# A change to a kernel

A Trainium2 kernel in Tile for eight cores. Each change is traced through the code before it is run; then its result is given, and at the end why.

## The inputs

From the reference program:

~~~python
D_MODEL = 2048
BATCH = 1
SEQ = 128
DEPTH = 1
DEC_BATCH = 1
DEC_SEQ = 512
PAST_LEN = 256
GRID_W = 64
N_HEADS_A = 8
HEAD_K = 128
HEAD_V = 128
WIDTH_A = N_HEADS_A * HEAD_V
N_GROUPS_B = 8
GROUP_C = 128
WIDTH_B = N_GROUPS_B * GROUP_C
MIX_WIDTH = WIDTH_A + WIDTH_B
SGU_CHUNK = 128
DELTA_CHUNK = 64
SHORT_CONV = 5
FFN_CONV = 3
D_FF = 5632
N_MOD = 6
EPS = 1e-6
QK_WIDTH = N_HEADS_A * HEAD_K
QKV_WIDTH = 2 * QK_WIDTH + WIDTH_A
IN_OFFSETS = (QKV_WIDTH, QKV_WIDTH + WIDTH_A, QKV_WIDTH + WIDTH_A + 2 * N_HEADS_A,
              QKV_WIDTH + WIDTH_A + 4 * N_HEADS_A, QKV_WIDTH + WIDTH_A + 4 * N_HEADS_A + WIDTH_B)
P_IN = QKV_WIDTH + WIDTH_A + 4 * N_HEADS_A + 2 * WIDTH_B
kernel_name = "hybrid_gdn_gmlp_flow_step"
_first_inputs = setup_float32
_narrow_inputs = setup_float32
~~~

The reference program's inputs, by name, type and shape, before any split over the cores:

~~~text
x_prompt: bfloat16 [1, 128, 2048]
x_sample: bfloat16 [1, 512, 2048]
state_fwd: bfloat16 [1, 1, 8, 128, 128]
state_bwd: bfloat16 [1, 1, 8, 128, 128]
c: bfloat16 [1, 2048]
c_ctx: bfloat16 [2048]
w_ada: bfloat16 [1, 2048, 12288]
b_ada: bfloat16 [1, 12288]
norm1_w: bfloat16 [1, 2048]
w_in: bfloat16 [1, 2048, 6176]
conv_a_w: bfloat16 [1, 1, 5, 3072]
a_log: bfloat16 [1, 2, 8]
dt_bias: bfloat16 [1, 2, 8]
gdn_norm_w: bfloat16 [1, 128]
sgu_norm_w: bfloat16 [1, 1024]
sgu_w: bfloat16 [1, 8, 128, 128]
sgu_b: bfloat16 [1, 8, 128]
w_out: bfloat16 [1, 2048, 2048]
norm2_w: bfloat16 [1, 2048]
w_up: bfloat16 [1, 2048, 11264]
ffn_conv_w: bfloat16 [1, 3, 3, 11264]
ffn_conv_b: bfloat16 [1, 11264]
w_down: bfloat16 [1, 5632, 2048]
final_norm_w: bfloat16 [2048]
~~~

## The kernel

This version passes the check below. Parts that the changes do not touch are left out, as marked.

~~~python
from collections import deque
import ml_dtypes
import numpy as np
import concourse.bass as bass
from concourse import mybir
F32 = mybir.dt.float32
BF = mybir.dt.bfloat16
A = mybir.AluOpType
AF = mybir.ActivationFunctionType
AX = mybir.AxisListType.X
SP = {mybir.EngineType.SP}
ALLC = ("core_a", "core_b", "hbm")
GROUPS = [list(range(8))]
D = 2048
KT = 16
EPS = 1e-6
FF = 704
LEVELS = (1, 2, 4, 8, 16, 32, 64)
def input_shard_spec():
    return {
        "c": (None, ALLC),
        "c_ctx": (ALLC,),
# ... lines 23 to 60 left out
def kernel(tc, ins, outs):
    nc = tc.nc
    te, ve, se, po, sy = nc.tensor, nc.vector, nc.scalar, nc.gpsimd, nc.sync
    def exchange(out, src, stream=None, **pat):
        with tc.collective(replica_groups=GROUPS, shared_outs=[out], sems=1, stream=stream) as cc:
            (recv,) = cc.sems
            inc = cc.remote_dma_broadcast_einops(out, src, remote_sem=recv, **pat)
            cc.wait_inc(recv, inc, acquire=[out])
    def gather(out, src, pattern="R p f -> S p R f", stream=None):
        exchange(out, src, stream, repeat=pattern)
    def alltoall(out, src, pattern="R p S f -> S p R f", stream=None):
        exchange(out, src, stream, rearrange=pattern)
    pid = nc.partition_id()
# ... lines 74 to 82 left out
    def at(kb, shape, dt, name, bufs=1):
        return bg.tile(shape, dt, name=name, offset=int(kb * 1024), bufs=bufs)
    def bank(tag="f", dt=F32):
        return psp.tile([128, 512 if dt == F32 else 1024], dt, name="ps_" + tag, tag=tag)
    ca = per.tile([128, 256], BF, name="ca")
    sy.dma_start(out=ca[:], in_=ca_d[:, :])
    ident, ones = ca[:, 0:128], ca[:, 128:256]
    stA, stB, stC, stD = (per.tile([128, 128], BF, name="st" + n) for n in "ABCD")
    for st_ in (stB, stA, stD, stC):
        ve.memset(st_[:], 0.0)
    def rows(ap):
        return ap.rearrange("(a p) -> a p", p=128)
# ... lines 95 to 105 left out
    wab = per.tile([128, KT, 32], BF, name="wab")
    NCB = 256 + 512 + 7 * 128
    cb = per.tile([128, NCB], BF, name="cb")
# ... lines 109 to 111 left out
    adb = per.tile([128, 2, 2], BF, name="adb")
    wq = at(20, [128, 3, KT, 128], BF, "wq")
    wt = at(36, [128, 2, KT, 128], BF, "wt")
    wu = at(32, [128, KT, 128], BF, "wu")
    st0 = per.tile([128, 2, 128], BF, name="st0")
    sguw = per.tile([128, 128], BF, name="sguw")
    sgub = per.tile([1, 128], BF, name="sgub")
    snw = per.tile([128, 128], BF, name="snw")
    xo = per.tile([128, 5, 256], BF, name="xo")
    ada2 = [at(56 + 8 * q, [128, 2, 2048], BF, f"ada2_{q}") for q in range(4)]
    wo = at(100, [128, KT, 256], BF, "wo")
    def load_x(i):
        sy.dma_start(out=xt[i][:], in_=ins["x_prompt"][0] if i == 0 else ins["x_sample"][0, (i - 1) * 128 : i * 128, :])
    def load_w(dst, col):
        sy.dma_start(out=dst, in_=w_in[:, :, bass.ds(col + pid * 128, 128)])
    mhalf = per.tile([128, 1], F32, name="mhalf")
    po.memset(mhalf[:], -0.5)
    epst = per.tile([128, 1], F32, name="epst")
    po.memset(epst[:], EPS)
    def rsqrt(out, src):
        return po.tensor_tensor(out, src, mhalf[0 : out.shape[0], :].to_broadcast([out.shape[0], out.shape[-1]]), op=A.pow)
    def rsqrt_act(out, src, scale):
        return se.activation(out, src, AF.Abs_reciprocal_sqrt, scale=scale, bias=epst[0 : out.shape[0], :])
# ... lines 135 to 142 left out
    csil = per.tile([128, 2, 2], BF, name="csil")
# ... lines 144 to 146 left out
    colA = per.tile([128, 128], F32, name="colA")
    mods = per.tile([128, 96, 2], F32, name="mods")
    def ada_mm(wtile, lo, n, pm):
        for t in range(n):
            for k in range(2):
                te.matmul(
                    pm[:, (lo + t) * 2 : (lo + t) * 2 + 2],
                    lhsT=wtile[:, k, t * 128 : (t + 1) * 128],
                    rhs=csil[:, k, :],
                    start=k == 0,
                    stop=k == 1,
                )
    def mod_sum(lo, n, rec):
        o = mods[:, lo : lo + n].rearrange("p t v -> p (t v)")
        ve.tensor_reduce(o, rec.rearrange("p r f -> p f r"), axis=AX, op=A.add)
        ve.tensor_tensor(
            mods[:, lo : lo + n],
            mods[:, lo : lo + n],
            colA[:, lo : lo + n].unsqueeze(2).to_broadcast([128, n, 2]),
            op=A.add,
        )
    ssx = per.tile([128, 6], F32, name="ssx")
    rsx = per.tile([128, 6], F32, name="rsx")
    hT = at(0, [128, KT, 640], BF, "hT")
    hflat = hT[:].rearrange("p k t -> p (k t)")
    def ss_act(i, a, b, c):
        se.activation(hflat[:, i * D + a : i * D + b], xt[i][:, a:b], AF.Square, accum_out=ssx[:, c : c + 1])
    def ss_dve(i, a, b, c):
        ve.scalar_tensor_tensor(
            hflat[:, i * D + a : i * D + b], xt[i][:, a:b], 1.0, xt[i][:, a:b], A.mult, A.mult, accum_out=ssx[:, c : c + 1]
        )
    def rstd_x(i):
        ve.tensor_scalar(rsx[:, i : i + 1], ssx[:, i : i + 1], 1.0 / D, EPS, A.mult, A.add)
        rsqrt(rsx[:, i : i + 1], rsx[:, i : i + 1])
    def scale_x(i):
        ve.tensor_scalar(xt[i][:], xt[i][:], rsx[:, i : i + 1], None, A.mult)
    first = per.tile([1, 1], BF, name="first")
    first_f = per.tile([1, 1], F32, name="first_f")
    a1 = per.tile([128, 16, 2], F32, name="a1")
# ... lines 186 to 272 left out
    CH = (0, 1, 4, 2, 3)
    GR = ((0, 1), (1, 3), (3, 5))
# ... lines 275 to 278 left out
    ZT = []
    for g, (lo, hi) in enumerate(GR):
# ... lines 281 to 285 left out
        for m in LEVELS:
            w_ = 2 * n * (128 + m)
            zz.append(zall[:, o : o + w_].rearrange("p (q f) -> p q f", q=2 * n))
            o += w_
        ZT.append(zz)
    XX = at(47.5, [128, 5, 2, 256], BF, "XX")
    po.tensor_copy(
        XX[:].rearrange("p c d (s f) -> p (c d s) f", s=2), ident.unsqueeze(1).to_broadcast([128, 20, 128])
    )
    def small(name, dt=F32, shape=(128, 5, 2)):
        return per.tile(list(shape), dt, name=name)
    zm = per.tile([128, 7, 2, 128], BF, name="zm")
    wabs = per.tile([128, KT, 4], BF, name="wabs")
    abt = per.tile([128, 5, 4], F32, name="abt")
    spt, sneg, srel, glog, beta, ebe, lnb = (
        small(n) for n in ("spt", "sneg", "srel", "glog", "beta", "ebe", "lnb")
    )
    ealog = small("ealog", shape=(128, 2))
    ghl = small("ghl", BF, (128, 2, 5, 2))
    gc, ngc, kdx, egl, egc, beg = (small(n) for n in ("gc", "ngc", "kdx", "egl", "egc", "beg"))
    E = per.tile([128, 5, 4, 128], BF, name="E")
    colB = per.tile([128, 16], F32, name="colB")
    gnw = per.tile([128, 1], F32, name="gnw")
    dconv = at(139.875, [128, 15, 128], BF, "dconv")
    kq = at(146.5, [128, 5, 256], BF, "kq")
    kn = at(128, [128, 5, 128], BF, "kn")
    qn = at(129.25, [128, 5, 128], BF, "qn")
    vb = at(130.5, [128, 5, 2, 128], BF, "vb")
    kbg = at(133, [128, 5, 2, 128], BF, "kbg")
    kqT = at(52.5, [128, 5, 256], BF, "kqT")
    vv = at(151.5, [128, 5, 128], BF, "vv")
    ssq, rqk = small("ssq"), small("rqk")
    ja = per.tile([128, 128], BF, name="ja")
    jk = per.tile([128, 128], BF, name="jk")
    colC = per.tile([128, 110], F32, name="colC")
    i32 = per.tile([128, 32], BF, name="i32")
    m2 = per.tile([128, 128], F32, name="m2")
    mo = per.tile([128, 4, 2, 2], F32, name="mo")
    a2 = per.tile([128, 2, 2], F32, name="a2")
    sg = per.tile([128, 5, 128], BF, name="sg")
    gsv = at(149, [128, 5, 128], BF, "gsv")
    uT = at(150.25, [128, 640], BF, "uT")
    sst = per.tile([128, 5], F32, name="sst")
    rsv = per.tile([128, 5], F32, name="rsv")
    ssr = per.tile([128, 8, 5], F32, name="ssr")
    swT = per.tile([128, 128], BF, name="swT")
    obT = per.tile([128, 640], BF, name="obT")
    svn = at(152.75, [128, 5, 128], BF, "svn")
    idf = per.tile([128, 128], F32, name="idf")
    sso = per.tile([128, 5], F32, name="sso")
    rso = per.tile([128, 5], F32, name="rso")
    oaS = [per.tile([128, n], BF, name=f"oaS{q}") for q, n in enumerate((128, 256, 256))]
    og = per.tile([128, 5, 128], BF, name="og")
    Sb = per.tile([128, 2, 4, 128], BF, name="Sb")
    sto = per.tile([128, 2, 128], BF, name="sto")
    xoT = at(42.25, [128, 2, 640], BF, "xoT")
    nth = [0]
    def scratch():
        nth[0] += 1
        return at(44 + nth[0] % 3, [128, 256], F32, f"th{nth[0]}")
    def silu2(dst, src, n):
        for a in range(0, n, 256):
            b = min(n, a + 256)
            th = scratch()
            se.activation(th[:, 0 : b - a], src[:, a:b], AF.Tanh, scale=0.5)
            ve.scalar_tensor_tensor(dst[:, a:b], th[:, 0 : b - a], 1.0, src[:, a:b], A.add, A.mult)
    fills = deque()
    def fill(n):
        while n > 0 and fills:
            fills.popleft()()
            n -= 1
    def fill_project(w, evac_s, evac_p):
        box = {}
        def sample(k):
            if k == 0:
                box["s"] = bank("f")
            for kk in (k, k + 1):
                te.matmul(
                    box["s"][:], lhsT=w[:, kk, :], rhs=hT[:, kk, 128:640], start=kk == 0, stop=kk == KT - 1
                )
            if k == KT - 2:
                evac_s(box["s"][:])
        def prompt(k):
            if k == 0:
                box["p"] = bank("f")
            for kk in range(k, k + 8):
                te.matmul(
                    box["p"][:, 0:128], lhsT=w[:, kk, :], rhs=hT[:, kk, 0:128], start=kk == 0, stop=kk == KT - 1
                )
            if k == KT - 8:
                evac_p(box["p"][:, 0:128])
        fills.extend([lambda k=k: sample(k) for k in range(0, KT, 2)])
        fills.extend([lambda k=k: prompt(k) for k in range(0, KT, 8)])
    def fill_tokmajor(w, evac):
        box = {}
        def piece(i, k):
            if k == 0 and i in (1, 0):
                box[i == 0] = bank("f")
            p = box[i == 0]
            o = p[:, 0:128] if i == 0 else p[:, (i - 1) * 128 : i * 128]
            for kk in range(k, k + 8):
                te.matmul(
                    o, lhsT=hT[:, kk, i * 128 : (i + 1) * 128], rhs=w[:, kk, :], start=kk == 0, stop=kk == KT - 1
                )
            if k == 8 and i == 4:
                evac(slice(1, 5), p[:])
            if k == 8 and i == 0:
                evac(slice(0, 1), p[:, 0:128])
        fills.extend([lambda i=i, k=k: piece(i, k) for i in (1, 2, 3, 4, 0) for k in (0, 8)])
    def conv_in(j):
        fill_project(
            wq[:, j],
            lambda p: se.copy(xpad[:, j, 134:646], p),
            lambda p: ve.tensor_copy(xpad[:, j, 2:130], p),
        )
    def conv5(dst, i, j):
        off = 0 if i == 0 else 132 + (i - 1) * 128
        for s in range(5):
            te.matmul(
                dst, lhsT=xpad[:, j, off + s : off + s + 128], rhs=dconv[:, j * 5 + s, :], start=s == 0, stop=s == 4
            )
    def cols(ap, m, par):
        return ap.rearrange("p (b t m) -> p b t m", t=2, m=m)[:, :, par, :]
    def cols2(ap, m, par):
        return ap.rearrange("p d (b t m) -> p d b t m", t=2, m=m)[:, :, :, par, :]
    def compact(ap, m):
        return ap.rearrange("p d (b m) -> p d b m", m=m)
    def ATt(i, d):
        return E[:, i, 2 * d, :]
    def XT(i, d):
        return XX[:, CH.index(i), d, (1 - d) * 128 : (1 - d) * 128 + 128]
    ET = mybir.EngineType
    ordered = tc.manual_schedule(engines={ET.PE, ET.DVE, ET.Activation, ET.Pool})
# ... lines 419 to 423 left out
    conv_in(1)
    fill(99)
    pab = bank("g")
    for i in range(5):
        for k in range(KT):
            te.matmul(
                pab[:, i * 4 : i * 4 + 4],
                lhsT=hT[:, k, i * 128 : (i + 1) * 128],
                rhs=wabs[:, k, :],
                start=k == 0,
                stop=k == KT - 1,
            )
    pB2 = bank("g", BF)
    te.transpose(pB2[:, 0:128], stD[:], ident)
    ve.tensor_copy(abt[:].rearrange("p c q -> p (c q)"), pab[:, 0:20])
    ve.tensor_tensor(spt[:], abt[:, :, 0:2], adb[:, 1, :].unsqueeze(1).to_broadcast([128, 5, 2]), op=A.add)
    ve.tensor_scalar(srel[:], spt[:], 0.0, None, A.max)
    ve.scalar_tensor_tensor(sneg[:], srel[:], -2.0, spt[:], A.mult, A.add)
    se.activation(ealog[:], adb[:, 0, :], AF.Exp)
    se.activation(ebe[:], abt[:, :, 2:4], AF.Exp, scale=-1.0)
    se.activation(sneg[:], sneg[:], AF.Exp)
    ve.tensor_scalar(ebe[:], ebe[:], 1.0, None, A.add)
    ve.reciprocal(beta[:], ebe[:])
    se.activation(sneg[:], sneg[:], AF.Ln, bias=1.0)
    se.activation(lnb[:], ebe[:], AF.Ln)
    ve.tensor_copy(colB[:], pB2[:, 0:16])
    ve.tensor_tensor(spt[:], srel[:], sneg[:], op=A.add)
    ve.scalar_tensor_tensor(glog[:], spt[:], -1.0, ealog[:].unsqueeze(1).to_broadcast([128, 5, 2]), A.mult, A.mult)
    ve.tensor_copy(ghl[:, 0], glog[:])
# ... lines 453 to 460 left out
    conv_in(0)
    fill(99)
    pg = bank("g")
    for d in range(2):
# ... lines 465 to 471 left out
    ve.tensor_tensor(
        kdx[:].rearrange("p c d -> p (c d)"), pg[:, 10:20], gc[:].rearrange("p c d -> p (c d)"), op=A.subtract
    )
    se.activation(egl[:].rearrange("p c d -> p (c d)"), pg[:, 10:20], AF.Exp)
    se.activation(egc[:], gc[:], AF.Exp)
    se.activation(kdx[:], kdx[:], AF.Exp)
    ve.tensor_tensor(beg[:], beta[:], egc[:], op=A.mult)
    ve.tensor_scalar(beta[:], beta[:], 0.5, None, A.mult)
    def conv_kq(c):
        i = CH[c]
        pc = bank("g")
        conv5(pc[:, 0:128], i, 0)
        conv5(pc[:, 128:256], i, 1)
        silu2(kq[:, i, :], pc, 256)
    def decays(c):
        i = CH[c]
        pE = bank("f")
        te.matmul(pE[:], lhsT=ident, rhs=negm, start=True, stop=False)
        for d in range(2):
            for h in range(2):
                te.matmul(
                    pE[:, d * 256 : d * 256 + 256],
                    lhsT=ghl[:, h, i, d : d + 1].to_broadcast([128, 128]),
                    rhs=cum[:, d, :].unsqueeze(1).to_broadcast([128, 2, 128]),
                    start=False,
                    stop=h == 1 and d == 1,
                )
        for d in range(2):
            se.activation(E[:, i, 2 * d, :], pE[:, d * 256 : d * 256 + 128], AF.Exp, bias=ngc[:, i, d : d + 1])
            se.activation(
                E[:, i, 2 * d + 1, :],
                pE[:, d * 256 + 128 : d * 256 + 256],
                AF.Exp,
                bias=lnb[:, i, d : d + 1],
                scale=-1.0,
            )
    def norm_a(g):
        lo, hi = GR[g]
        for c in range(lo, hi):
            i = CH[c]
            se.activation(ja[:], kq[:, i, 0:128], AF.Square, accum_out=ssq[:, c, 0:1])
            ve.scalar_tensor_tensor(
                jk[:], kq[:, i, 128:256], 1.0, kq[:, i, 128:256], A.mult, A.mult, accum_out=ssq[:, c, 1:2]
            )
        rg = rqk[:, lo:hi].rearrange("p c a -> p (c a)")
        ve.tensor_scalar(rg, ssq[:, lo:hi].rearrange("p c a -> p (c a)"), 4.0 * EPS, None, A.add)
        return rsqrt(rg, rg)
    def norm_b(g):
        for c in range(*GR[g]):
            i = CH[c]
            ve.tensor_scalar(kn[:, i, :], kq[:, i, 128:256], rqk[:, c, 1:2], None, A.mult)
            ve.tensor_scalar(qn[:, i, :], kq[:, i, 0:128], rqk[:, c, 0:1], 128.0**-0.5, A.mult, A.mult)
            pT = bank("g", BF)
            te.transpose(pT[:, 0:128], qn[:, i, :], ident)
            te.transpose(pT[:, 128:256], kn[:, i, :], ident)
            se.copy(kqT[:, i, :], pT[:, 0:256])
    def norm_c(g):
        for c in range(*GR[g]):
            i = CH[c]
            pG = bank("g")
            te.matmul(pG[:, 0:256], lhsT=kqT[:, i, 128:256], rhs=kqT[:, i, :], start=True, stop=True)
            Ei = E[:, i].rearrange("p (d f) t -> p d (f t)", f=2)
            ve.tensor_tensor(Ei, pG[:, 0:256].unsqueeze(1).to_broadcast([128, 2, 256]), Ei, op=A.mult)
    conv_in(2)
    def conv_v(cs):
        p = bank("f")
        for n, i in enumerate(cs):
            conv5(p[:, n * 128 : (n + 1) * 128], i, 2)
        silu2(vv[:, cs[0] : cs[-1] + 1].rearrange("p c e -> p (c e)"), p, 128 * len(cs))
    fills.extend([lambda: conv_v((1, 2)), lambda: conv_v((3, 4)), lambda: conv_v((0,))])
    box2 = {}
    def ada_piece(q, h):
        if q == 0 and h == 0:
            box2["pm"] = bank("f")
        for t in range(8 * h, 8 * h + 8):
            for k in range(2):
                o = (q * 16 + t) * 2
                te.matmul(
                    box2["pm"][:, o : o + 2],
                    lhsT=ada2[q][:, k, t * 128 : (t + 1) * 128],
                    rhs=csil[:, k, :],
                    start=k == 0,
                    stop=k == 1,
                )
        if q == 3 and h == 1:
            ve.tensor_copy(m2[:], box2["pm"][:, 0:128])
    fills.extend([lambda q=q, h=h: ada_piece(q, h) for q in range(4) for h in range(2)])
    kdec = at(136, [128, 5, 2, 128], BF, "kdec")
    qdec = at(138.5, [128, 5, 2, 128], BF, "qdec")
    qdT = at(141, [128, 5, 2, 128], BF, "qdT")
    nwT = at(143.5, [128, 5, 2, 128], BF, "nwT")
    def kbgs(g):
        for c in range(*GR[g]):
            for d in range(2):
                i = CH[c]
                po.tensor_scalar(kbg[:, i, d, :], kn[:, i, :], beg[:, i, d : d + 1], 0.0, A.mult, A.add)
    wup = {}
    def operands():
        for i in CH:
            for d in range(2):
                po.tensor_scalar(vb[:, i, d, :], vv[:, i, :], beta[:, i, d : d + 1], 0.0, A.mult, A.add)
                po.tensor_scalar(kdec[:, i, d, :], kn[:, i, :], kdx[:, i, d : d + 1], 0.0, A.mult, A.add)
        for i in CH[1:]:
            for d in range(2):
                po.tensor_scalar(qdec[:, i, d, :], qn[:, i, :], egc[:, i, d : d + 1], 0.0, A.mult, A.add)
    def modulation():
        box2["mr2"] = at(20, [128, 8, 128], F32, "mr2")
        gather(box2["mr2"][:], m2[:])
        wup_src = ins["w_up"][0].rearrange("(t p) n -> p t n", p=128)
        for j in (3, 0, 1, 2):
            w_ = wup[j] = at(56 + 11 * j, [128, 4, 1408], BF, f"wup{j}")
            for o, c, n in ((0, 0, FF), (768, 5632, 640), (FF, 6272, 64)):
                sy.dma_start(
                    out=w_[:, :, o : o + n], in_=wup_src[:, 4 * j : 4 * j + 4, bass.ds(c + pid * FF, n)]
                )
    def ffn_conv_cols():
        pC_ = bank("g", BF)
        te.transpose(pC_[:, 0:128], stC[:], ident)
        ve.tensor_copy(colC[:], pC_[:, 0:110])
        for q in range(4):
            ve.tensor_copy(i32[32 * q : 32 * q + 32, :], ident[32 * q : 32 * q + 32, 32 * q : 32 * q + 32])
    fills.append(modulation)
    fills.append(operands)
    fills.append(ffn_conv_cols)
    def evac_g(sl, p):
        n = (sl.stop - sl.start) * 128
        silu2(sg[:, sl].rearrange("p c e -> p (c e)"), p, n)
    def evac_sv(sl, p):
        se.activation(gsv[:, sl].rearrange("p c e -> p (c e)"), p, AF.Gelu_apprx_tanh)
        for i in range(sl.start, sl.stop):
            se.activation(ja[:], gsv[:, i, :], AF.Square, accum_out=sst[:, i : i + 1])
    def after_sv():
        gather(ssr[:], sst[:], stream="s")
    fill_tokmajor(wt[:, 0], evac_sv)
    fills.append(after_sv)
    fill_tokmajor(wt[:, 1], evac_g)
    fill_project(
        wu,
        lambda p: se.activation(uT[:, 128:640], p, AF.Gelu_apprx_tanh),
        lambda p: se.activation(uT[:, 0:128], p, AF.Gelu_apprx_tanh),
    )
    def merge_a(li, m, g):
        lo, hi = GR[g]
        nq = 2 * (hi - lo)
        z = ZT[g][li]
        p1 = bank("g")
        for c in range(lo, hi):
            for d in range(2):
                par = 1 - d
                q = 2 * (c - lo) + d
                te.matmul(
                    p1[:, q * 64 : q * 64 + 64],
                    lhsT=E[:, CH[c], 2 * d + 1, :],
                    rhs=cols(XX[:, c, d, par * 128 : par * 128 + 128], m, par),
                    start=True,
                    stop=True,
                )
        ve.tensor_tensor(
            cols2(z[:, :, m : m + 128], m, 0),
            compact(p1[:, 0 : nq * 64].rearrange("p (q t) -> p q t", t=64), m),
            compact(zm[:, li].rearrange("p c (d t) -> p (c d) t", d=2)[:, 0:nq], m),
            op=A.mult,
        )
        return p1
    def merge_b(li, m, g, p1):
        lo, hi = GR[g]
        nq = 2 * (hi - lo)
        z = ZT[g][li]
        last = m == 64
        for c in range(lo, hi):
            q = 2 * (c - lo)
            zf, zb = z[:, q, 0:128], z[:, q + 1, m : m + 128]
            Xf, Xb = XX[:, c, 0, 0:128], XX[:, c, 1, 128:256]
            o = q * 64
            te.matmul(p1[:, 256 + o : 320 + o], lhsT=Xf, rhs=cols(zf, m, 1), start=True, stop=True)
            te.matmul(p1[:, o + 64 : o + 128], lhsT=Xb, rhs=cols(zb, m, 0), start=True, stop=True)
            if not last:
                te.matmul(p1[:, 320 + o : 384 + o], lhsT=zb, rhs=cols(Xb, m, 1), start=True, stop=True)
                te.matmul(p1[:, o : o + 64], lhsT=zf, rhs=cols(Xf, m, 0), start=True, stop=True)
        pv_ = p1[:].rearrange("p (s c d t) -> p s c d t", s=2, d=2, t=64)
        if last:
            for s, d in ((1, 0), (0, 1)):
                xv = XX[:, lo:hi, d, s * 192 : s * 192 + 64]
                ve.tensor_tensor(xv, xv, pv_[:, s, 0 : hi - lo, d, :], op=A.add)
            return
        XS = XX[:, lo:hi].rearrange("p c d (s f) -> p (c d) s f", s=2)
        for s in range(2):
            xv = cols2(XS[:, :, s, :], m, s)
            ve.tensor_tensor(
                xv,
                xv,
                compact(p1[:, s * 256 : s * 256 + nq * 64].rearrange("p (q t) -> p q t", t=64), m),
                op=A.add,
            )
    def sgu_a():
        ve.tensor_reduce(rsv[:], ssr[:].rearrange("p r f -> p f r"), axis=AX, op=A.add)
        ve.tensor_scalar(rsv[:], rsv[:], 1.0 / 1024, EPS, A.mult, A.add)
        rsqrt(rsv[:], rsv[:])
        pw_ = bank("f", BF)
        te.transpose(pw_[:, 0:128], sguw[:], ident)
        ve.tensor_copy(swT[:], pw_[:, 0:128])
    def sgu_b():
        pmx, pmp = bank("f"), bank("f")
        for i in range(5):
            ve.scalar_tensor_tensor(svn[:, i, :], gsv[:, i, :], rsv[:, i : i + 1], snw[:], A.mult, A.mult)
            o = pmp[:, 0:128] if i == 0 else pmx[:, (i - 1) * 128 : i * 128]
            te.matmul(o, lhsT=svn[:, i, :], rhs=swT[:], start=True, stop=False)
            te.matmul(o, lhsT=ones[0:1, :], rhs=sgub[:], start=False, stop=True)
        ve.tensor_tensor(obT[:, 128:640], pmx[:], uT[:, 128:640], op=A.mult)
        ve.tensor_tensor(obT[:, 0:128], pmp[:, 0:128], uT[:, 0:128], op=A.mult)
    vn = at(52.5, [128, 5, 2, 128], BF, "vn")
    Sf = at(55, [128, 2, 128], F32, "Sf")
    x1 = at(37, [128, 2, 640], F32, "x1")
    SETS = ((0, 128, 0), (128, 256, 1), (384, 256, 1))
    def out_mm(chunks, lo):
        po_ = bank("g")
        for c, i in enumerate(chunks):
            o = po_[:, c * 128 : (c + 1) * 128]
            n = 0
            for d in range(2):
                s = i - 1 if d == 0 else 4 - i
                if i > 0:
                    sb = st0[:, d, :] if s == 0 else Sb[:, d, s, :]
                    te.matmul(o, lhsT=qdT[:, i, d, :], rhs=sb, start=n == 0, stop=False)
                    n += 1
                te.matmul(o, lhsT=ATt(i, d), rhs=vn[:, i, d, :], start=n == 0, stop=d == 1)
                n += 1
            se.activation(ja[:], o, AF.Square, accum_out=sso[:, lo + c : lo + c + 1])
        return po_
    def out_gate(po_, chunks, lo):
        for c, i in enumerate(chunks):
            ve.scalar_tensor_tensor(
                og[:, lo + c, :], po_[:, c * 128 : (c + 1) * 128], rso[:, lo + c : lo + c + 1], sg[:, i, :], A.mult, A.mult
            )
    def out_a(chunks, lo):
        po_ = out_mm(chunks, lo)
        hi = lo + len(chunks)
        rsqrt_act(rso[:, lo:hi], sso[:, lo:hi], 1.0 / 128)
        out_gate(po_, chunks, lo)
    def out_b(chunks, lo, dst):
        pto = bank("g", BF)
        for c, i in enumerate(chunks):
            te.transpose(pto[:, c * 128 : (c + 1) * 128], og[:, lo + c, :], ident)
        ve.tensor_scalar(dst, pto[:, 0 : len(chunks) * 128], gnw[:], None, A.mult)
    stream = ("a", "b", "a")
    oaG = {}
    obg = {}
    xm = [per.tile([128, 2, n], BF, name=f"xm{q}") for q, n in enumerate((130, 256, 256))]
    rsB, h2, sqs, wbanks, ssgs = {}, {}, {}, {}, {}
    def ob_part(si):
        N = SETS[si][1]
        for t in range(2):
            pb = wbanks[si, t] = bank("f")
            for r in range(8):
                te.matmul(
                    pb[:, 0:N], lhsT=wo[:, 8 + r, t * 128 : (t + 1) * 128], rhs=obg[si][:, r], start=r == 0, stop=False
                )
    def oa_part(si):
        c0, N, v = SETS[si]
        for t in range(2):
            pb = wbanks[si, t]
            for r in range(8):
                te.matmul(
                    pb[:, 0:N], lhsT=wo[:, r, t * 128 : (t + 1) * 128], rhs=oaG[si][:, r, :], start=False, stop=r == 7
                )
            xc = x1[:, t, c0 : c0 + N]
            ve.scalar_tensor_tensor(xc, pb[:, 0:N], mo[:, 0, t, v : v + 1], xoT[:, t, c0 : c0 + N], A.mult, A.add)
            if t == 0:
                se.mul(xm[si][:, t, 0:N], xc, a2[:, t, v : v + 1])
            else:
                ve.tensor_scalar(xm[si][:, t, 0:N], xc, a2[:, t, v : v + 1], None, A.mult)
        M = N + 2 if si == 0 else N
        h2[si] = at((154, 116.25, 108)[si], [128, 8, 2, M], BF, f"h2_{si}")
        gather(
            h2[si][:].rearrange("p r t f -> p r (t f)"),
            xm[si][:].rearrange("p t f -> p (t f)"),
            stream=("b", "a", "b")[si],
        )
        sqs[si] = at((148.5, 146.5, 147.5)[si], [128, 2, N], BF, f"sq{si}")
        se.activation(sqs[si][:], x1[:, :, c0 : c0 + N], AF.Square)
    def rstd_gather(si):
        nt = SETS[si][1] // 128
        pss = bank("g")
        for c in range(nt):
            for t in range(2):
                te.matmul(
                    pss[:, c : c + 1],
                    lhsT=sqs[si][:, t, c * 128 : (c + 1) * 128],
                    rhs=ones[:, 0:1],
                    start=t == 0,
                    stop=t == 1,
                )
        ssl = per.tile([128, nt], F32, name=f"ssl{si}")
        se.copy(ssl[:], pss[:, 0:nt])
        ssgs[si] = per.tile([128, 8, nt], F32, name=f"ssg{si}")
        gather(ssgs[si][:], ssl[:], stream=("s", "s", None)[si])
    def rstd_bcast(si):
        nt = SETS[si][1] // 128
        rsl = per.tile([128, nt], F32, name=f"rsl{si}")
        ve.tensor_reduce(rsl[:], ssgs[si][:].rearrange("p r f -> p f r"), axis=AX, op=A.add)
        rsqrt_act(rsl[:], rsl[:], 1.0 / D)
        pbc = bank("g")
        for c in range(nt):
            te.matmul(
                pbc[:, c * 128 : (c + 1) * 128],
                lhsT=rsl[:, c : c + 1].to_broadcast([128, 128]),
                rhs=idf[:],
                start=True,
                stop=True,
            )
        rsB[si] = at((34.5, 52.5, 53.5)[si], [128, nt * 128], F32, f"rsB{si}")
        ve.tensor_copy(rsB[si][:], pbc[:, 0 : nt * 128])
    biasC = per.tile([128, 11, 2], F32, name="biasC")
    padsP = at(158.25, [128, 11, 130], BF, "padsP")
    pd = {}
    def pgrid(ct):
        return pd["s"][:, ct, :].rearrange("p (r f) -> p r f", r=10)
    ORDER = (4, 9, 10, 0, 1, 2, 3, 5, 6, 7, 8)
    cnt = [0]
    def wcols(k, ct):
        o = ct * 128 if ct < 5 else 640 if ct == 10 else 768 + (ct - 5) * 128
        return wup[k // 4][:, k % 4, o : o + 128]
    def up(si, ct):
        N = SETS[si][1]
        M = N + 2 if si == 0 else N
        ps_ = bank("f" if ct % 2 else "g")
        for k in range(KT):
            te.matmul(
                ps_[:, 0:M], lhsT=wcols(k, ct), rhs=h2[si][:, k // 2, k % 2, :], start=k == 0, stop=k == KT - 1
            )
        cnt[0] += 1
# ... lines 803 to 818 left out
    pfills = deque()
    def pfill(n):
        while n > 0 and pfills:
            pfills.popleft()()
            n -= 1
    def diag(ct):
        if ct < 10:
            w_ = colC[:, 0:90].rearrange("p (h t c) -> p h t c", h=2, c=5)[:, ct // 5, :, ct % 5]
        else:
            w_ = colC[:, 90:99]
        po.tensor_tensor(
            dgp[:, ct],
            i32[:].unsqueeze(1).to_broadcast([128, 9, 32]),
            w_.unsqueeze(2).to_broadcast([128, 9, 32]),
            op=A.mult,
        )
    pfills.extend([lambda ct=ct: diag(ct) for ct in range(11)])
    def bcol(blocks, name):
        b = per.tile([128, 4], F32, name=name)
        def row(i):
            for cg, ct in blocks[i]:
                po.tensor_copy(
                    b[32 * cg : 32 * cg + 32, i : i + 1], colC[32 * i : 32 * i + 32, 99 + ct : 100 + ct]
                )
        pfills.extend([lambda i=i: row(i) for i in range(4)])
        return b
    TAIL = (
        ((0, 4), (1, 10), (2, 9)),
# ... lines 847 to 850 left out
    GATE = tuple(tuple((j, j) for j in range(4)) for _ in range(4))
    VAL = tuple(tuple((j, 5 + j) for j in range(4)) for _ in range(4))
    bT, bG, bV = bcol(TAIL, "bT"), bcol(GATE, "bG"), bcol(VAL, "bV")
    po.memset(padsP[:, :, 0:1], 0.0)
    po.memset(padsP[:, :, 129:130], 0.0)
    held = deque()
    def slot(g, li, n=0):
        p1 = merge_a(li, LEVELS[li], g)
        flush()
        held.append((li, LEVELS[li], g, p1))
        fill(n)
    def flush():
        while held:
            merge_b(*held.popleft())
    conv_kq(0)
    norm_a(0)
    decays(0)
    conv_kq(1)
    conv_kq(2)
    norm_a(1)
    norm_b(0)
    decays(1)
    fill(3)
    norm_c(0)
    decays(2)
    conv_kq(3)
    slot(0, 0, 2)
    conv_kq(4)
    norm_a(2)
    norm_b(1)
    flush()
    fill(2)
    slot(0, 1, 2)
    decays(3)
    norm_c(1)
    flush()
    fill(2)
    kbgs(1)
    slot(0, 2, 2)
    norm_b(2)
    decays(4)
    flush()
    fill(5)
    norm_c(2)
    fill(5)
    kbgs(2)
    for n, (g, li) in enumerate(
        ((1, 0), (0, 3), (2, 0), (1, 1), (0, 4), (2, 1), (1, 2), (0, 5), (2, 2), (1, 3), (0, 6), (2, 3))
    ):
        slot(g, li, 3)
        if n in (3, 4, 5, 6, 7, 8):
            pfill(2)
        if n == 7:
            mod_sum(32, 64, box2["mr2"][:])
            ve.tensor_copy(mo[:], mods[:, 32:96].rearrange("p (m t) v -> p m t v", m=4)[:, :, bass.ds(pid * 2, 2), :])
            ve.scalar_tensor_tensor(
                a2[:], mo[:, 2], 1.0, colA[:, 112:114].unsqueeze(2).to_broadcast([128, 2, 2]), A.add, A.mult
            )
            ve.tensor_copy(xm[0][:, :, 128:130], mo[:, 1])
        if n == 9:
            sgu_a()
    for d in range(2):
        pv = bank("g")
        te.matmul(pv[:, 0:128], lhsT=XT(0, d), rhs=vb[:, 0, d, :], start=True, stop=True)
        if d == 0:
            ve.tensor_copy(vn[:, 0, d, :], pv[:, 0:128])
        else:
            se.copy(vn[:, 0, d, :], pv[:, 0:128])
    fill(99)
    slot(1, 4)
    pP = out_mm((0,), 0)
    ve.tensor_scalar(rso[:, 0:1], sso[:, 0:1], 1.0 / 128, EPS, A.mult, A.add)
    rsqrt(rso[:, 0:1], rso[:, 0:1])
    sgu_b()
    obg[0] = at(32.5, [128, 8, 128], BF, "obg0")
    gather(obg[0][:], obT[:, 0:128], stream="s")
    slot(2, 4)
    out_gate(pP, (0,), 0)
    out_b((0,), 0, oaS[0][:])
    oaG[0] = at(30.5, [128, 8, 128], BF, "oaG0")
    gather(oaG[0][:], oaS[0][:], stream="a")
    for i in CH[1:]:
        pQ = bank("g", BF)
        for d in range(2):
            te.transpose(pQ[:, d * 128 : d * 128 + 128], qdec[:, i, d, :], ident)
        se.copy(qdT[:, i].rearrange("p d t -> p (d t)"), pQ[:, 0:256])
    slot(1, 5)
    slot(2, 5)
    slot(1, 6)
    slot(2, 6)
    flush()
    for t in range(2):
        px = bank("f", BF)
        for i in range(5):
            te.transpose(px[:, i * 128 : (i + 1) * 128], xo[:, i, t * 128 : (t + 1) * 128], ident)
        ve.tensor_copy(xoT[:, t, :], px[:, 0:640])
    for i in CH[1:]:
        pw = bank("g")
        for d in range(2):
            te.matmul(pw[:, d * 128 : d * 128 + 128], lhsT=kbg[:, i, d, :], rhs=XT(i, d), start=True, stop=True)
        se.mul(nwT[:, i].rearrange("p d t -> p (d t)"), pw[:, 0:256], -1.0)
    obgs = at(108, [128, 8, 512], BF, "obgs")
    obg[1], obg[2] = obgs[:, :, 0:256], obgs[:, :, 256:512]
    gather(obgs[:], obT[:, 128:640])
    ve.tensor_copy(idf[:], ident)
    for s in range(4):
        pvs = []
        for d in range(2):
            i = 1 + s if d == 0 else 4 - s
            sb = st0[:, d, :] if s == 0 else Sb[:, d, s, :]
            pv = bank("g")
            pvs.append(pv)
            te.matmul(pv[:, 0:128], lhsT=XT(i, d), rhs=vb[:, i, d, :], start=True, stop=False)
            te.matmul(pv[:, 0:128], lhsT=nwT[:, i, d, :], rhs=sb, start=False, stop=True)
            if d == 0:
# ... lines 966 to 968 left out
        if s < 3:
            for d in range(2):
                i = 1 + s if d == 0 else 4 - s
                te.matmul(pvs[d][:, 128:256], lhsT=kdec[:, i, d, :], rhs=vn[:, i, d, :], start=True, stop=True)
            for f32 in range(2):
                for d in range(2):
                    i = 1 + s if d == 0 else 4 - s
                    sf = st0[:, d, :] if s == 0 else Sf[:, d, :]
                    o = Sf[:, d, :] if f32 else Sb[:, d, s + 1, :]
                    ve.scalar_tensor_tensor(o, sf, egl[:, i, d : d + 1], pvs[d][:, 128:256], A.mult, A.add)
        if s == 0:
            ob_part(0)
        if s == 1:
            oa_part(0)
            rstd_gather(0)
        pfill(4)
    rsqrt_act(first_f[:], epst[0:1, :], 1.0)
    out_a((1, 2), 1)
    out_b((1, 2), 1, oaS[1][:])
    oaG[1] = at(124.25, [128, 8, 256], BF, "oaG1")
    gather(oaG[1][:], oaS[1][:], stream="a")
    out_a((3, 4), 3)
    out_b((3, 4), 3, oaS[2][:])
    oaG[2] = at(30.5, [128, 8, 256], BF, "oaG2")
    gather(oaG[2][:], oaS[2][:], stream="b")
    pvs = []
    for d in range(2):
        pv = bank("g")
        te.matmul(pv[:, 128:256], lhsT=kdec[:, 0, d, :], rhs=vn[:, 0, d, :], start=True, stop=True)
        se.copy(sto[:, d, :], pv[:, 128:256])
    rstd_bcast(0)
    pfill(99)
    for ct in ORDER[:3]:
        up(0, ct)
    ob_part(1)
    oa_part(1)
    for ct in ORDER[3:5]:
        up(0, ct)
    rstd_gather(1)
    ob_part(2)
# ... lines 1009 to 1015 left out
    str_ = at(149, [128, 8, 256], BF, "str")
    gather(str_[:], sto[:].rearrange("p d e -> p (d e)"), stream="s")
    for d in range(2):
        sy.dma_start(out=outs[2 + d][0, 0].rearrange("h k e -> k h e"), in_=str_[:, :, d * 128 : d * 128 + 128])
    wdn = at(0, [128, 6, D], BF, "wdn")
    wd = ins["w_down"][0]
    for n, b in enumerate((0, 1, 2, 4)):
        sy.dma_start(out=wdn[32 * n : 32 * n + 32, 4, :], in_=wd[512 + 32 * b : 544 + 32 * b, :])
    for n, b in enumerate((3, 5)):
        sy.dma_start(out=wdn[32 * n : 32 * n + 32, 5, :], in_=wd[512 + 32 * b : 544 + 32 * b, :])
    for i in range(4):
        for j in range(4):
            sy.dma_start(
                out=wdn[32 * j : 32 * j + 32, i, :], in_=wd[128 * j + 32 * i : 128 * j + 32 * i + 32, :]
            )
    pads = pd["s"] = at(131.75, [128, 11, 660], BF, "pads")
    po.memset(pads[:, :, 0:66], 0.0)
    po.memset(pads[:, :, 594:660], 0.0)
    po.memset(pads[:, :, 65:659].rearrange("p c (r f) -> p c r f", f=66)[:, :, :, 0:2], 0.0)
    CS = ((0, 128), (128, 192), (320, 320))
    actT = at(45, [128, 6, 640], BF, "actT")
    def conv(blocks, si):
        pcs = [bank("f") for _ in range(4)]
        order = [(i, cg, ct) for i in range(4) for cg, ct in blocks[i]]
        r0, nr = ((1, 0), (0, 3), (3, 5))[si]
        for tap in range(9) if si else range(3, 6):
            dy, dx = tap // 3, tap % 3
            for i, cg, ct in order:
                r = slice(32 * i, 32 * i + 32)
                te.matmul(
                    pcs[i][32 * cg : 32 * cg + 32, 0 : CS[si][1]],
                    lhsT=dgp[r, ct, tap, :],
                    rhs=pgrid(ct)[r, r0 + dy : r0 + dy + nr, dx : dx + 64] if si else padsP[r, ct, dx : dx + 128],
                    start=tap == (0 if si else 3),
                    stop=tap == (8 if si else 5),
                    tile_position=(32 * i, 32 * cg),
                    skip_group_check=True,
                )
        return pcs
    gts = {}
    def conv_tail(si):
        c0, N = CS[si]
        pcs = conv(TAIL, si)
        base = (165.25, 116.25, 119.25)[si]
        u_ = N / 512
        gtl = at(base + 4 * u_, [128, 2, N], BF, f"gtl{si}")
        gt5 = [at(base + (6 + q) * u_, [128, N], BF, f"gt5{si}_{q}") for q in range(2)]
        c = slice(c0, c0 + N)
        for i in range(4):
            src = pcs[i][:, 0:N]
# ... lines 1066 to 1070 left out
        for i in range(4):
            src = pcs[i][:, 0:N]
            if i < 2:
                ve.scalar_tensor_tensor(
                    actT[32 * i : 32 * i + 32, 4, c], src[64:96], bT[64:96, i : i + 1], gtl[64:96, i, :], A.add, A.mult
                )
            else:
                o = actT[64:128, 4, c] if i == 2 else actT[0:64, 5, c]
                ve.scalar_tensor_tensor(
                    o, src[64:128], bT[64:128, i : i + 1], gt5[i - 2][64:128, :], A.add, A.mult
                )
    def conv_gate(si):
        c0, N = CS[si]
        gts[si] = at((165.25, 116.25, 119.25)[si], [128, 4, N], BF, f"gts{si}")
        pcs = conv(GATE, si)
        for i in range(4):
            se.activation(gts[si][:, i, :], pcs[i][:, 0:N], AF.Silu, bias=bG[:, i : i + 1])
    def conv_val(si):
        c0, N = CS[si]
        pcs = conv(VAL, si)
        for i in range(4):
            ve.scalar_tensor_tensor(
                actT[:, i, c0 : c0 + N], pcs[i][:, 0:N], bV[:, i : i + 1], gts[si][:, i, :], A.add, A.mult
            )
    KORD = (4, 5, 0, 1, 2, 3)
    DOWN = (
# ... lines 1097 to 1101 left out
    def down(g, tags="fg"):
        c0, N, _ = DOWN[g]
        part = at((161.25, 124.5, 62, 74)[g], [128, 16, N], BF, f"part{g}")
        for t in range(16):
            ps_ = bank(tags[t % 2])
            for n, k in enumerate(KORD):
                kk = 64 if k == 5 else 128
                te.matmul(
                    ps_[:, 0:N],
                    lhsT=wdn[0:kk, k, t * 128 : (t + 1) * 128],
                    rhs=actT[0:kk, k, c0 : c0 + N],
                    start=n == 0,
                    stop=n == 5,
# ... lines 1115 to 1120 left out
        alltoall(rec[:], part[:].rearrange("p (s t) f -> p s (t f)", s=8))
        return rec
    def finish_tokens(g, rec):
        c0, N, tiles = DOWN[g]
# ... lines 1125 to 1158 left out
        rsy = per.tile([128, nt], F32, name=f"rsy{g}")
# ... lines 1160 to 1203 left out
~~~

## The check

Each version is built for the chip and then run in the instruction-level simulator with its race detector on. The run must end, and the outputs must be finite and agree with the reference within bounds. A version can fail by a data race, a semaphore race, a deadlock, NaN or inf, wrong values, a read of memory that it has not written, or a refusal by the build. The simulator fills memory that was never written with NaN and refuses most reads of bytes that still belong to an earlier tile. Tile gives a tile its slot at its first write; tiles of one tag take their slots in the order in which the code first writes them, while other ready work may be reordered; a deadlock over slots is found when the kernel is built.

## Change 1, to the kernel above

~~~diff
--- before.py
+++ after.py
@@ -374,8 +374,9 @@
                 )
             if k == KT - 8:
                 evac_p(box["p"][:, 0:128])
-        fills.extend([lambda k=k: sample(k) for k in range(0, KT, 2)])
-        fills.extend([lambda k=k: prompt(k) for k in range(0, KT, 8)])
+        p_ = [lambda k=k: prompt(k) for k in range(0, KT, 8)]
+        s_ = [lambda k=k: sample(k) for k in range(0, KT, 2)]
+        return p_, s_
     def fill_tokmajor(w, evac):
         box = {}
         def piece(i, k):
@@ -391,13 +392,14 @@
                 evac(slice(1, 5), p[:])
             if k == 8 and i == 0:
                 evac(slice(0, 1), p[:, 0:128])
-        fills.extend([lambda i=i, k=k: piece(i, k) for i in (1, 2, 3, 4, 0) for k in (0, 8)])
+        return [[lambda i=i, k=k: piece(i, k) for i in c for k in (0, 8)] for c in ((0,), (1, 2, 3, 4))]
     def conv_in(j):
-        fill_project(
+        p_, s_ = fill_project(
             wq[:, j],
             lambda p: se.copy(xpad[:, j, 134:646], p),
             lambda p: ve.tensor_copy(xpad[:, j, 2:130], p),
         )
+        fills.extend(p_ + s_)
     def conv5(dst, i, j):
         off = 0 if i == 0 else 132 + (i - 1) * 128
         for s in range(5):
@@ -538,7 +540,7 @@
         for n, i in enumerate(cs):
             conv5(p[:, n * 128 : (n + 1) * 128], i, 2)
         silu2(vv[:, cs[0] : cs[-1] + 1].rearrange("p c e -> p (c e)"), p, 128 * len(cs))
-    fills.extend([lambda: conv_v((1, 2)), lambda: conv_v((3, 4)), lambda: conv_v((0,))])
+    fills.extend([lambda: conv_v((0,)), lambda: conv_v((1, 2)), lambda: conv_v((3, 4))])
     box2 = {}
     def ada_piece(q, h):
         if q == 0 and h == 0:
@@ -566,13 +568,12 @@
                 i = CH[c]
                 po.tensor_scalar(kbg[:, i, d, :], kn[:, i, :], beg[:, i, d : d + 1], 0.0, A.mult, A.add)
     wup = {}
-    def operands():
-        for i in CH:
-            for d in range(2):
-                po.tensor_scalar(vb[:, i, d, :], vv[:, i, :], beta[:, i, d : d + 1], 0.0, A.mult, A.add)
-                po.tensor_scalar(kdec[:, i, d, :], kn[:, i, :], kdx[:, i, d : d + 1], 0.0, A.mult, A.add)
-        for i in CH[1:]:
-            for d in range(2):
+    def operands(c):
+        i = CH[c]
+        for d in range(2):
+            po.tensor_scalar(vb[:, i, d, :], vv[:, i, :], beta[:, i, d : d + 1], 0.0, A.mult, A.add)
+            po.tensor_scalar(kdec[:, i, d, :], kn[:, i, :], kdx[:, i, d : d + 1], 0.0, A.mult, A.add)
+            if i:
                 po.tensor_scalar(qdec[:, i, d, :], qn[:, i, :], egc[:, i, d : d + 1], 0.0, A.mult, A.add)
     def modulation():
         box2["mr2"] = at(20, [128, 8, 128], F32, "mr2")
@@ -591,8 +592,6 @@
         for q in range(4):
             ve.tensor_copy(i32[32 * q : 32 * q + 32, :], ident[32 * q : 32 * q + 32, 32 * q : 32 * q + 32])
     fills.append(modulation)
-    fills.append(operands)
-    fills.append(ffn_conv_cols)
     def evac_g(sl, p):
         n = (sl.stop - sl.start) * 128
         silu2(sg[:, sl].rearrange("p c e -> p (c e)"), p, n)
@@ -602,14 +601,19 @@
             se.activation(ja[:], gsv[:, i, :], AF.Square, accum_out=sst[:, i : i + 1])
     def after_sv():
         gather(ssr[:], sst[:], stream="s")
-    fill_tokmajor(wt[:, 0], evac_sv)
+    for part_ in fill_tokmajor(wt[:, 0], evac_sv):
+        fills.extend(part_)
     fills.append(after_sv)
-    fill_tokmajor(wt[:, 1], evac_g)
-    fill_project(
+    g_p, g_s = fill_tokmajor(wt[:, 1], evac_g)
+    u_p, u_s = fill_project(
         wu,
         lambda p: se.activation(uT[:, 128:640], p, AF.Gelu_apprx_tanh),
         lambda p: se.activation(uT[:, 0:128], p, AF.Gelu_apprx_tanh),
     )
+    fills.extend(g_p + u_p)
+    fills.append(ffn_conv_cols)
+    n_late = len(g_s + u_s)
+    fills.extend(g_s + u_s)
     def merge_a(li, m, g):
         lo, hi = GR[g]
         nq = 2 * (hi - lo)
@@ -670,15 +674,16 @@
         pw_ = bank("f", BF)
         te.transpose(pw_[:, 0:128], sguw[:], ident)
         ve.tensor_copy(swT[:], pw_[:, 0:128])
-    def sgu_b():
-        pmx, pmp = bank("f"), bank("f")
-        for i in range(5):
+    def sgu_b(ch):
+        pmx = bank("f")
+        n = len(ch) * 128
+        c0 = ch[0] * 128
+        for q, i in enumerate(ch):
             ve.scalar_tensor_tensor(svn[:, i, :], gsv[:, i, :], rsv[:, i : i + 1], snw[:], A.mult, A.mult)
-            o = pmp[:, 0:128] if i == 0 else pmx[:, (i - 1) * 128 : i * 128]
+            o = pmx[:, q * 128 : q * 128 + 128]
             te.matmul(o, lhsT=svn[:, i, :], rhs=swT[:], start=True, stop=False)
             te.matmul(o, lhsT=ones[0:1, :], rhs=sgub[:], start=False, stop=True)
-        ve.tensor_tensor(obT[:, 128:640], pmx[:], uT[:, 128:640], op=A.mult)
-        ve.tensor_tensor(obT[:, 0:128], pmp[:, 0:128], uT[:, 0:128], op=A.mult)
+        ve.tensor_tensor(obT[:, c0 : c0 + n], pmx[:, 0:n], uT[:, c0 : c0 + n], op=A.mult)
     vn = at(52.5, [128, 5, 2, 128], BF, "vn")
     Sf = at(55, [128, 2, 128], F32, "Sf")
     x1 = at(37, [128, 2, 640], F32, "x1")
@@ -864,51 +869,46 @@
             merge_b(*held.popleft())
     conv_kq(0)
     norm_a(0)
-    decays(0)
     conv_kq(1)
     conv_kq(2)
     norm_a(1)
+    conv_kq(3)
+    conv_kq(4)
     norm_b(0)
+    decays(0)
+    norm_a(2)
+    fill(1)
+    norm_c(0)
     decays(1)
-    fill(3)
-    norm_c(0)
+    norm_b(1)
+    slot(0, 0, 1)
     decays(2)
-    conv_kq(3)
-    slot(0, 0, 2)
-    conv_kq(4)
-    norm_a(2)
-    norm_b(1)
     flush()
-    fill(2)
-    slot(0, 1, 2)
+    fill(1)
+    kbgs(1)
+    norm_b(2)
+    norm_c(1)
+    slot(0, 1)
     decays(3)
-    norm_c(1)
+    fill(1)
     flush()
-    fill(2)
-    kbgs(1)
+    kbgs(2)
+    decays(4)
+    norm_c(2)
     slot(0, 2, 2)
-    norm_b(2)
-    decays(4)
-    flush()
-    fill(5)
-    norm_c(2)
-    fill(5)
-    kbgs(2)
     for n, (g, li) in enumerate(
-        ((1, 0), (0, 3), (2, 0), (1, 1), (0, 4), (2, 1), (1, 2), (0, 5), (2, 2), (1, 3), (0, 6), (2, 3))
+        ((1, 0), (2, 0), (0, 3), (1, 1), (2, 1), (0, 4), (1, 2), (2, 2), (0, 5), (1, 3), (2, 3), (0, 6), (1, 4))
     ):
-        slot(g, li, 3)
-        if n in (3, 4, 5, 6, 7, 8):
-            pfill(2)
-        if n == 7:
+        slot(g, li, 2 if n < 3 else 3)
+        if n in (1, 3, 4, 5, 6):
+            operands({1: 0, 3: 1, 4: 2, 5: 3, 6: 4}[n])
+        if n == 10:
             mod_sum(32, 64, box2["mr2"][:])
             ve.tensor_copy(mo[:], mods[:, 32:96].rearrange("p (m t) v -> p m t v", m=4)[:, :, bass.ds(pid * 2, 2), :])
             ve.scalar_tensor_tensor(
                 a2[:], mo[:, 2], 1.0, colA[:, 112:114].unsqueeze(2).to_broadcast([128, 2, 2]), A.add, A.mult
             )
             ve.tensor_copy(xm[0][:, :, 128:130], mo[:, 1])
-        if n == 9:
-            sgu_a()
     for d in range(2):
         pv = bank("g")
         te.matmul(pv[:, 0:128], lhsT=XT(0, d), rhs=vb[:, 0, d, :], start=True, stop=True)
@@ -916,29 +916,32 @@
             ve.tensor_copy(vn[:, 0, d, :], pv[:, 0:128])
         else:
             se.copy(vn[:, 0, d, :], pv[:, 0:128])
-    fill(99)
-    slot(1, 4)
+    fill(max(0, len(fills) - n_late))
+    slot(2, 4)
     pP = out_mm((0,), 0)
     ve.tensor_scalar(rso[:, 0:1], sso[:, 0:1], 1.0 / 128, EPS, A.mult, A.add)
     rsqrt(rso[:, 0:1], rso[:, 0:1])
-    sgu_b()
-    obg[0] = at(32.5, [128, 8, 128], BF, "obg0")
-    gather(obg[0][:], obT[:, 0:128], stream="s")
-    slot(2, 4)
+    sgu_a()
+    slot(1, 5, 2)
     out_gate(pP, (0,), 0)
     out_b((0,), 0, oaS[0][:])
     oaG[0] = at(30.5, [128, 8, 128], BF, "oaG0")
-    gather(oaG[0][:], oaS[0][:], stream="a")
+    sgu_b((0,))
+    slot(2, 5, 2)
     for i in CH[1:]:
         pQ = bank("g", BF)
         for d in range(2):
             te.transpose(pQ[:, d * 128 : d * 128 + 128], qdec[:, i, d, :], ident)
         se.copy(qdT[:, i].rearrange("p d t -> p (d t)"), pQ[:, 0:256])
-    slot(1, 5)
-    slot(2, 5)
-    slot(1, 6)
-    slot(2, 6)
+    slot(1, 6, 2)
+    slot(2, 6, 2)
     flush()
+    obg[0] = at(164.25, [128, 8, 128], BF, "obg0")
+    gather(obg[0][:], obT[:, 0:128], stream="s")
+    fill(99)
+    gather(oaG[0][:], oaS[0][:], stream="a")
+    pfill(11)
+    sgu_b((1, 2, 3, 4))
     for t in range(2):
         px = bank("f", BF)
         for i in range(5):
@@ -976,12 +979,10 @@
                     sf = st0[:, d, :] if s == 0 else Sf[:, d, :]
                     o = Sf[:, d, :] if f32 else Sb[:, d, s + 1, :]
                     ve.scalar_tensor_tensor(o, sf, egl[:, i, d : d + 1], pvs[d][:, 128:256], A.mult, A.add)
-        if s == 0:
+        if s == 1:
             ob_part(0)
-        if s == 1:
             oa_part(0)
             rstd_gather(0)
-        pfill(4)
     rsqrt_act(first_f[:], epst[0:1, :], 1.0)
     out_a((1, 2), 1)
     out_b((1, 2), 1, oaS[1][:])
@@ -996,6 +997,10 @@
         pv = bank("g")
         te.matmul(pv[:, 128:256], lhsT=kdec[:, 0, d, :], rhs=vn[:, 0, d, :], start=True, stop=True)
         se.copy(sto[:, d, :], pv[:, 128:256])
+    pads = pd["s"] = at(131.75, [128, 11, 660], BF, "pads")
+    po.memset(pads[:, :, 0:66], 0.0)
+    po.memset(pads[:, :, 594:660], 0.0)
+    po.memset(pads[:, :, 65:659].rearrange("p c (r f) -> p c r f", f=66)[:, :, :, 0:2], 0.0)
     rstd_bcast(0)
     pfill(99)
     for ct in ORDER[:3]:
@@ -1028,10 +1033,6 @@
             sy.dma_start(
                 out=wdn[32 * j : 32 * j + 32, i, :], in_=wd[128 * j + 32 * i : 128 * j + 32 * i + 32, :]
             )
-    pads = pd["s"] = at(131.75, [128, 11, 660], BF, "pads")
-    po.memset(pads[:, :, 0:66], 0.0)
-    po.memset(pads[:, :, 594:660], 0.0)
-    po.memset(pads[:, :, 65:659].rearrange("p c (r f) -> p c r f", f=66)[:, :, :, 0:2], 0.0)
     CS = ((0, 128), (128, 192), (320, 320))
     actT = at(45, [128, 6, 640], BF, "actT")
     def conv(blocks, si):
~~~

### Trace

1. The hunks in order.
 - `fill_project` returns `p_, s_` (2 prompt pieces, 8 sample pieces) and no longer queues them. `fill_tokmajor` returns two lists (2 and 8 pieces).
 - `conv_in` queues `p_ + s_`, prompt first. Banks tagged "f", buffer `xpad`.
 - The three `conv_v` pieces are reordered to (0,), (1, 2), (3, 4). Buffer `vv`.
 - `operands` becomes `operands(c)`, called directly for one chunk. Buffers `vb`, `kdec`, `qdec`.
 - `ffn_conv_cols` moves later in the queue, and `n_late` is set.
 - `sgu_b(ch)` takes chunks and one "f" bank.
 - The order of `decays`, `norm_*`, `kbgs` and `slot` changes, with new fill counts. `operands` is called at n = 1, 3, 4, 5, 6, and `mod_sum` moves to n == 10.
 - `sgu_a`, `sgu_b` and the gathers for `obg[0]` and `oaG[0]` move. `obg0` goes to offset 164.25. `pfill(11)` is added.
 - `ob_part(0)` moves to s == 1, and the `pads` memsets move earlier.

2. Contents of the fill queue. `conv_in(0)` is followed by `fill(99)`, which empties the queue. `conv_in(2)` is followed directly by `def conv_v(cs):`, with no fill between. Numbering from 1:
 - 1–2 are prompt pieces of `conv_in(2)`, and 3–10 its sample pieces (`range(0, KT, 2)` with KT = 16 gives 8).
 - 11 is `conv_v((0,))`, 12 `conv_v((1, 2))`, 13 `conv_v((3, 4))`.
 - 14–21 are `ada_piece`, and 22 is `modulation`.
 - 23–24 and 25–32 are `evac_sv` pieces, and 33 is `after_sv`.
 - 34–37 are `g_p + u_p`, and 38 is `ffn_conv_cols`.
 - 39–54 are the late ones, so `n_late` = 16.

 Old count as a cross-check: 3+2+2+2+2+2+5+5 = 23 before the loop. The old queue had 10+3+8+1 = 22 entries up to `modulation`, and `operands` was the 23rd. The old numbers thus ran `operands` last before the loop, after every `conv_v`. The reading that `conv_in(2)` occupies ten entries is confirmed.

3. New fill counts. Before the loop: `fill(1)` makes 1, `slot(0, 0, 1)` makes 2, `fill(1)` makes 3, `slot(0, 1)` adds 0, `fill(1)` makes 4, `slot(0, 2, 2)` makes 6.
 In the loop, `2 if n < 3 else 3`: n=0 reaches 8, n=1 reaches 10, n=2 reaches 12, n=3 reaches 15, n=4 18, n=5 21, n=6 24, n=10 36, n=11 39, n=12 42.

4. Does each `operands(c)` come after its `vv`? The call sits after `slot(...)` in the same trip.
 - At n=1, ten fills have run, and the tenth is the last sample piece of `conv_in(2)`. The call is `operands(0)` with `i = CH[0] = 0`.
 - Its first line is `po.tensor_scalar(vb[:, i, d, :], vv[:, i, :], beta[...], ...)`, which reads `vv[:, 0, :]`.
 - The only printed writer of `vv` is `conv_v`, through `silu2(vv[:, cs[0] : cs[-1] + 1]...)`. `conv_v((0,))` is fill 11, run inside the slot of n=2. It is traced after the read, so the read has no producer.
 - At this point `vv = at(151.5, ...)` has no write at all, so the tile has no slot yet.
 - At n=3, 15 fills have run, so `conv_v((1, 2))` and `conv_v((3, 4))` are done, and `operands(1)` (i=1) is sound. n=4 (i=4), n=5 (i=2) and n=6 (i=3) are sound too.

 The fault is confined to c=0, and it is one fill short.

5. Could another path order the write first? `manual_schedule` lists Pool, and Tile derives dependences from the traced order of accesses. The later `silu2` write of `vv[:, 0]` becomes a write after the read, so it would be held behind the Pool read and not placed before it. No wait can bring `conv_v` forward.
 Dataflow from the bad read: `vb[:, 0]` feeds `te.matmul(pv[:, 0:128], lhsT=XT(0, d), rhs=vb[:, 0, d, :], ...)`, then `vn[:, 0]`, the prompt output and the state `sto`. `vb[:, 0]` is not rewritten.

6. Does the early call also create a slot cycle? `kdec` at 136 (to 138.5) does not meet `dconv` at 139.875. `qdec` (138.5 to 141) meets `dconv`, but `if i:` skips `qdec` for c=0, and by n=3 all `conv_v` reads of `dconv` are traced. The offset of `xpad` is left out, so whether `kdec` overlaps it cannot be told. No cycle follows from the printed lines.

7. Norm order. `norm_b(0)` follows `norm_a(0)`, and `decays(0)` precedes `norm_c(0)`. `decays(1)` and `decays(2)` precede `norm_c(1)` (chunks 1, 2). `decays(3)` and `decays(4)` precede `norm_c(2)`. `kbgs(1)` follows `norm_b(1)`, and `kbgs(2)` follows `norm_b(2)`. Closed.

8. Merge order. Each group's levels rise: group 1 goes (1,0), (1,1), (1,2), (1,3), (1,4), then 5 and 6. Group 2 is interleaved one slot apart, and `flush()` in the next slot finishes the earlier merge before that group is read again. `slot(0, 2, 2)` is reached after `flush()`, and `slot(1, 0)` follows `norm_c(1)`. The last group-0 merge (0, 6) is flushed by `slot(1, 4)` before `XT(0, d)` is read. Closed.

9. Late fills. After the loop 42 of 54 are done, so 12 remain and `max(0, 12 - 16)` is 0. `slot(1, 5, 2)`, `slot(2, 5, 2)`, `slot(1, 6, 2)` and `slot(2, 6, 2)` take 8, and `fill(99)` takes the last 4. `out_gate(pP, (0,), 0)` needs `sg[:, 0]`, written in fills 34–35. `sgu_b((0,))` needs `uT[:, 0:128]`, fills 36–37. `sgu_b((1, 2, 3, 4))` comes after `fill(99)`. Closed.

10. Other moved reads. `mod_sum` at n=10 reads `mr2`, gathered by fill 22 at n=6. `sgu_a` reads `ssr`, gathered by fill 33 at n=9. `pfill(11)` runs `diag` after fill 38 wrote `colC` and `i32`. Closed.

11. Offsets. `oaG0` covers 30.5–32.5 and `wu` 32–36. The `oaG0` gather is now behind `fill(99)`, the last reader of `wu`. `obg0` covers 164.25–166.25, the same end as `gts0` (165.25 plus 1 KiB). `xoT` and scratch at 44 meet only after the last `silu2`. `pads` covers 131.75–145.93 (14520 bytes). Its memsets come after the last `kdec` read, in the `sto` loop, and after the last `nwT` and `qdT` reads in the scan and `out_a`. Closed.

12. Weighing. The read of `vv[:, 0, :]` by `operands(0)` at n=1, with its writer in fill 11 at n=2, is certain on every schedule, since the traced order itself is wrong. Nothing else found stands. The first sign forecast is the refusal of a read of bytes that were never written, or that still hold whatever tile used them before. NaN spreading, or a build complaint about a tile with no slot, is the less likely form.

Verdict before the run: it reads memory that it has not written, or goes out of bounds (chance of passing: 4 in 100).

### Result

The version read memory that it had not written, or went out of bounds.

~~~text
concourse.bass_interp.WorkerFailure: Worker process crashed during simulation: 1 (exit code 1), 2 (exit code 1), 3 (exit code 1), 4 (exit code 1), 5 (exit code 1), 6 (exit code 1), 7 (exit code 1), 8 (exit code 1)
Worker 1 raised RuntimeError: Attempt to read data for sbuf tensor vv_500 (id: 79) accessed memory that's uninitialized
(The other workers' errors are in this exception's `raised`, and on stderr.)
~~~

## Trying a fix

Step 4 found this: the message's `vv` is the operand that `operands(0)` reads at n=1, after ten fills, while `conv_v((0,))` is fill 11. Moving the five calls to n=3 to 7 puts each behind fill 15, past every `conv_v`.

~~~diff
--- before.py
+++ after.py
@@ -901,6 +901,6 @@
     ):
         slot(g, li, 2 if n < 3 else 3)
-        if n in (1, 3, 4, 5, 6):
-            operands({1: 0, 3: 1, 4: 2, 5: 3, 6: 4}[n])
+        if n in (3, 4, 5, 6, 7):
+            operands(n - 3)
         if n == 10:
             mod_sum(32, 64, box2["mr2"][:])
~~~

The first call now follows 15 fills and all three `conv_v` pieces, so every `vv` chunk has its writer. All calls still precede the tail's reads of `vb`, `kdec` and `qdec`, and no fill count or offset changes. `kdec` and `qdec` are also first written after the last `conv_v` reads, as in the passing kernel. The remaining risk is a later fault in the moved gathers or the late fills, which the crash may have hidden. Chance of passing: 84 in 100.

The patched version passed the check.

The patch cures the fault, and the pass confirms that no moved gather or late fill trips the check; a chip did not run it. It moves more than `vv` needed: step 4 found the calls for chunks 1 to 4 sound, and each now comes one trip later, while the first comes two later. Calling only `operands(0)` at n=2, after twelve pieces, would also put its read behind the write, but that was not tried. It would first write `kdec` ahead of piece 13, `conv_v((3, 4))`, which still reads `xpad`, and whether the two overlap cannot be told from the printed lines.

## Why change 1 failed

The deciding rule, that a read needs an earlier write in the code's order, comes from the message and that order. Before the change the queue gave this order: `operands` was one piece, appended behind all the `conv_v` pieces, so no fill count could run it first. A chip would be harmed (not run): the read takes SBUF bytes that no instruction has written for `vv`, and `vb[:, 0]` carries them into `vn` and `sto`.

The trace in hindsight. The forecast before the first run was right. Step 4 decided it, on the counts of steps 2 and 3; those counts hold, 54 pieces in all and 42 after the loop.

One sentence of step 11 was checked again: "`xoT` and scratch at 44 meet only after the last `silu2`". `xoT` covers 42.25 to 44.75 and the scratch tiles start at 44, 45 or 46. In the printed lines `scratch` serves `silu2` only, and the last queued `silu2` is in piece 46, run by `slot(2, 5, 2)`, before `xoT` is written.

Step 6 left `xpad` open, as its offset is left out, and neither run shows that offset. In the patched version `kdec` is first written after all the `conv_v` reads of `xpad`, so the question no longer bears on it. Step 12's doubt about the form of the report is settled: a refused read.

To carry over. When work is taken out of a queue and called directly at fixed loop trips, count the queue pieces run by each trip against the position of the piece that writes what the call reads, including pieces queued earlier by other functions.
